# A change to a kernel

A Trainium2 kernel in raw Bass. Each change is traced through the code before it is run; then its result is given, and at the end why.

## The inputs

From the reference program:

~~~python
D_MODEL = 1024
BATCH = 1
SEQ = 256
DEPTH = 2
CHUNK = 64
N_META = 16
Q_BLOCK = 128
EPS = 1e-6
ROPE_THETA = 10000.0
RET_HEADS = 4
RET_QK_DIM = 128
RET_V_DIM = 128
RET_QK_W = RET_HEADS * RET_QK_DIM
RET_WIDTH = RET_HEADS * RET_V_DIM
MLA_HEADS = 4
MLA_NOPE = 128
MLA_ROPE = 64
MLA_V = 128
MLA_Q_RANK = 256
MLA_KV_RANK = 128
MLA_WIDTH = MLA_HEADS * MLA_V
MIX_WIDTH = RET_WIDTH + MLA_WIDTH
IN_SIZES = (RET_QK_W, RET_QK_W, RET_WIDTH, RET_WIDTH, MLA_Q_RANK, MLA_KV_RANK, MLA_ROPE)
D_IN = sum(IN_SIZES)
IN_SPLITS = tuple(int(s) for s in np.cumsum(IN_SIZES)[:-1])
D_FF = 3584
N_EXPERTS = 8
TOP_K = 2
N_DENSE = (DEPTH + 1) // 2
N_MOE = DEPTH // 2
kernel_name = "hybrid_retention_mla_moe_chunk_causal"
_drawn_inputs = setup_inputs
def setup_inputs(seed: int = 0) -> dict:
    key = jax.random.key(seed)
    ks = jax.random.split(key, 24)
    f32 = jnp.float32
    def nrm(k, shape, fan_in):
        return jax.random.normal(k, shape, f32) * (fan_in ** -0.5)
    def gain(k, shape):
        return 1.0 + 0.02 * jax.random.normal(k, shape, f32)
    return {
        "x": jax.random.normal(ks[0], (BATCH, SEQ, D_MODEL), f32),
        "meta_tokens": jax.random.normal(ks[1], (N_META, D_MODEL), f32),
        "attn_norm": gain(ks[2], (DEPTH, D_MODEL)),
        "w_in": nrm(ks[3], (DEPTH, D_MODEL, D_IN), D_MODEL),
        "q_norm": gain(ks[4], (DEPTH, MLA_Q_RANK)),
        "w_uq": nrm(ks[5], (DEPTH, MLA_Q_RANK, MLA_HEADS * (MLA_NOPE + MLA_ROPE)), MLA_Q_RANK),
        "kv_norm": gain(ks[6], (DEPTH, MLA_KV_RANK)),
        "w_ukv": nrm(ks[7], (DEPTH, MLA_KV_RANK, MLA_HEADS * (MLA_NOPE + MLA_V)), MLA_KV_RANK),
        "ret_out_gain": gain(ks[8], (DEPTH, RET_WIDTH)),
        "mla_out_gain": gain(ks[9], (DEPTH, MLA_WIDTH)),
        "w_out": nrm(ks[10], (DEPTH, MIX_WIDTH, D_MODEL), MIX_WIDTH),
        "ffn_norm": gain(ks[11], (DEPTH, D_MODEL)),
        "dense_w_gate": nrm(ks[12], (N_DENSE, D_MODEL, D_FF), D_MODEL),
        "dense_w_up": nrm(ks[13], (N_DENSE, D_MODEL, D_FF), D_MODEL),
        "dense_w_down": nrm(ks[14], (N_DENSE, D_FF, D_MODEL), D_FF),
        "router_w": nrm(ks[15], (N_MOE, D_MODEL, N_EXPERTS), D_MODEL),
        "moe_w_gate": nrm(ks[16], (N_MOE, N_EXPERTS, D_MODEL, D_FF), D_MODEL),
        "moe_w_up": nrm(ks[17], (N_MOE, N_EXPERTS, D_MODEL, D_FF), D_MODEL),
        "moe_w_down": nrm(ks[18], (N_MOE, N_EXPERTS, D_FF, D_MODEL), D_FF),
        "final_norm": gain(ks[19], (D_MODEL,)),
    }
def setup_inputs(seed=0):
    import zlib
    import numpy as np
    out = dict(_drawn_inputs(seed))
    spreads = {}
    factors = {'ret_out_gain': 4.641, 'final_norm': 8.163, 'q_norm': 3.572, 'ffn_norm': 3.396}
    for name, (base, spread) in spreads.items():
        noise = np.random.default_rng([zlib.crc32(name.encode()), seed]).standard_normal(out[name].shape)
        drawn = base * np.exp(spread * noise) if base else spread * noise
        out[name] = __import__('jax').numpy.asarray(drawn.astype(out[name].dtype))
    for name, factor in factors.items():
        out[name] = (out[name] * factor).astype(out[name].dtype)
    return out
~~~

## The kernel

This version passes the check below. Parts that the changes do not touch are left out, as marked.

~~~python
from contextlib import ExitStack
import numpy as np
import concourse.bass as bass
from concourse import mybir
F32 = mybir.dt.float32
F32R = mybir.dt.float32r
I32 = mybir.dt.int32
ALU = mybir.AluOpType
ACT = mybir.ActivationFunctionType
AX = mybir.AxisListType
P = 128
D = 1024
DK = D // P
META = 16
FRAMES = 256
L = META + FRAMES
CHUNK = 64
EPS = 1e-6
HEADS = 4
# ... lines 20 to 40 left out
MOE_AT = 2 * ATTN_UNITS + FFN_UNITS
N_UNITS = MOE_AT + EXPERTS * FFN_UNITS
MOE_CHUNKS = DFF // 512
U_UQ, U_UKV, U_RV, U_RG, U_T1, U_T2, U_WO = 6, 7, 8, 10, 12, 13, 14
G_ATTN, G_FFN, G_RET, G_MLA, G_Q, G_KV, G_COLS = 0, 16, 32, 40, 48, 52, 54
C_COS, C_SIN, C_COS64, C_SIN64 = 0, L, 2 * L, 3 * L
C_ID = 4 * L
C_TRI, C_SW, C_SW64, C_IOTA = C_ID + P, C_ID + 2 * P, C_ID + 3 * P, C_ID + 4 * P
C_LOW = C_IOTA + CAP
C_PACK = C_LOW + EXPERTS * EXPERTS
C_ROW = C_PACK + 7 * P // 4
C_COLS = C_ROW + HEADS * P
# ... lines 53 to 60 stand in the diff
N_ROPES = len(ROPES)
DIRECT = (U_UQ, U_UKV, U_T1, U_T2)
def ffn_order():
    order = [("g", 0), ("u", 0)]
    for c in range(1, CHUNKS):
        order += [("g", c), ("u", c), ("d", c - 1)]
    return order + [("d", CHUNKS - 1)]
def moe_order():
    order = [(kind, 0, i) for kind in "gu" for i in range(2)]
    for c in range(1, MOE_CHUNKS):
        order += [(kind, c, i) for kind in "gu" for i in range(2)] + [("d", c - 1, i) for i in range(2)]
    return order + [("d", MOE_CHUNKS - 1, i) for i in range(2)]
# ... lines 73 to 84 left out
def build(nc, stream, h0, gains, router_w, fnorm, consts, out):
    with ExitStack() as ctx:
        def sb(name, shape, dt=F32):
            return ctx.enter_context(nc.sbuf_tensor(name, shape, dt))
        def sem(name):
            return ctx.enter_context(nc.semaphore(name))
        ring = sb("ring", [P, SLOTS, UNIT])
        w_hi = sb("w_hi", [P, HSLOTS, UNIT], F32R)
        w_lo = sb("w_lo", [P, HSLOTS, UNIT], F32R)
        hT = sb("hT", [P, DK, L])
        sq = sb("sq", [P, 8 * L])
        sq3 = sq[:, :].rearrange("p (k t) -> p k t", k=8)
        scratch = sb("scratch", [P, SCRATCH])
        parts = sb("parts", [P, 24 * L], F32R)
        hi = parts[:, 0:8 * L].rearrange("p (k t) -> p k t", k=8)
# ... lines 100 to 105 stand in the diff
        ae_hi, ae_lo = [ae[:, 0, :], ae[:, 1, :]], [ae[:, 2, :], ae[:, 3, :]]
        g_sb = sb("g_sb", [P, G_COLS])
        c_sb = sb("c_sb", [P, C_COLS])
        rw_sb = sb("rw_sb", [P, DK, EXPERTS])
        rw_gain = sb("rw_gain", [P, DK, EXPERTS])
        ones = sb("ones", [P, P])[:, :]
        warm = sb("warm", [P, 1])
        eps_sb = sb("eps_sb", [P, 1])
        nmx = sb("nmx", [P, HEADS, 3])
        sums = sb("sums", [P, HEADS, 3])
        rounds_sb = sb("rounds_sb", [P, 1], I32)
        fn_sb = sb("fn_sb", [P, D])
# ... lines 118 to 125 left out
        qT, kT, rg = carve3(HEADS, L), carve3(HEADS, L), carve3(HEADS, L)
        qn, kn = carve3(HEADS, L), carve3(HEADS, L)
        rv, vm = carve3(3, 512), carve3(3, 512)
# ... lines 129 to 156 left out
        bank = [ctx.enter_context(nc.psum_tensor(f"bank{i}", [P, 512], F32)) for i in range(8)]
        slot_in = [sem(f"slot_in{i}") for i in range(SLOTS)]
        direct_used, split_hi, split_lo, w_used = sem("direct_used"), sem("split_hi"), sem("split_lo"), sem("w_used")
        hnf_ready, hi_ready, af_ready, mixf_ready, mix_hi = (
            sem("hnf_ready"), sem("hi_ready"), sem("af_ready"), sem("mixf_ready"), sem("mix_hi"))
# ... lines 162 to 169 left out
        sq_ready, ms_done, std_ready, hn_ready, h_added = (
            sem("sq_ready"), sem("ms_done"), sem("std_ready"), sem("hn_ready"), sem("h_added"))
# ... lines 172 to 177 left out
        silu_g, mix_ready, wo_done = sem("silu_g"), sem("mix_ready"), sem("wo_done")
# ... lines 179 to 210 left out
        def p_of(h):
            return sq[:, h * 2 * L:h * 2 * L + MASK + META]
# ... lines 213 to 215 left out
        def _(sp):
# ... lines 217 to 224 left out
            for half in range(2):
                sp.dma_start(hT[:, 4 * half:4 * half + 4, :], h0[:, 4 * half:4 * half + 4, :]).then_inc(x_in[half], 16)
# ... lines 227 to 264 left out
        def _(pool):
            nc.gpsimd.memset(ones, 1.0).then_inc(ones_set, 1)
# ... lines 267 to 274 left out
        def _(pe):
            used_up = []
            def release(i, inc):
                if inc is not None:
                    i.then_inc(inc, 1)
                elif used_up:
                    i.then_inc(*used_up.pop(0))
                return i
            def mm(dst, lhsT, rhs, start, stop, inc=None):
                return release(nc.tensor.matmul(dst, lhsT, rhs, start=start, stop=stop), inc)
            def turn(dst, src, inc=None):
                n = src.shape[0]
                return release(nc.tensor.transpose(dst, src, ident[0:n, 0:n]), inc)
            def mm3(dst, sta, mov, start, stop, inc=None):
# ... lines 289 to 294 stand in the diff
                    mm(norm_bank(n)[:, 0:L], ones, sq3[:, k, :], k == 0, k == DK - 1, ms_done if k == DK - 1 else None)
            def attention(layer):
                u0 = base_of(layer)
                def rot_bank(name, cols=L):
                    o = o_(name, layer)
                    if o >= 4:
                        pe.wait_ge(out_free, o - 3)
                    return bank[o % 4][:, 0:cols]
                def proj(name, unit, half):
                    dst = rot_bank(name)
                    w = [x.rearrange("p (k c) -> p k c", k=DK)[:, :, half * P:(half + 1) * P] for x in split(pe, u0 + unit)]
                    for k in range(DK):
                        mm3(dst, [x[:, k, :] for x in w], [hi[:, k, :], lo[:, k, :]], k == 0, k == DK - 1,
                            out_done if k == DK - 1 else None)
                    if half:
                        used_up.append((w_used, 1))
                def proj_first(names):
                    dst = [rot_bank(name) for name in names]
                    w = [x.rearrange("p (k c) -> p k c", k=DK) for x in split(pe, u0)]
                    for g, (k0, k1) in enumerate(GROUPS):
                        pe.wait_ge(hn_ready, 2 * layer * len(GROUPS) + g + 1)
                        for half in range(2):
                            for k in range(k0, k1):
                                mm3(dst[half], [x[:, k, half * P:(half + 1) * P] for x in w], [hi[:, k, :], lo[:, k, :]],
                                    k == 0, k == DK - 1, out_done if k == DK - 1 else None)
                    used_up.append((w_used, 1))
                def swap(r):
# ... lines 322 to 325 left out
                    mm(bank[4 + r % 2][:, 0:L], m, raw[:, r % 3, :], True, True, swap_done)
                def ones_sum(name, srcs):
                    dst = rot_bank(name)
                    for i, x in enumerate(srcs):
                        mm(dst, ones, x, i == 0, i == len(srcs) - 1, out_done if i == len(srcs) - 1 else None)
                def up_q(name, tile):
# ... lines 332 to 336 left out
                    for k in range(2):
                        mm(dst, w[:, k, tile * P:(tile + 1) * P], cq[:, k, :], k == 0, k == 1, out_done if k else None)
                def tok_rows(src, t):
                    p0, n = TILES[t]
                    return src[:, p0:p0 + n]
                def latent_scores(h):
# ... lines 343 to 349 left out
                    for t, (c0, n) in enumerate([(0, META + P), (META + P, L), (MASK, META)]):
                        d = dst[0:TILES[t][1], c0:c0 + n]
                        mm(d, tok_rows(qn[:, h, :], t), kn[:, h, 0:n], True, False)
                        mm(d, tok_rows(qpe[x:x + 64, h // 2, :], t), kpe[x:x + 64, 0:n], False, True,
                           sc_done if t == 2 else None)
                def pair(u):
                    if u == 0:
                        pe.wait_ge(swap_read, N_ROPES * (layer + 1))
                    elif u == 1:
                        pe.wait_ge(sc_free, HEADS * (layer + 1))
                    elif u < 6:
# ... lines 361 to 364 left out
                def prob_transposes(h):
# ... lines 366 to 368 left out
                    a, b, m = p[:, 0:META + P], p[:, META + P:MASK], p[0:META, MASK:MASK + META]
                    turn(x[:, 0:P], a[:, META:META + P])
                    turn(x[:, P:2 * P], b[:, META:META + P])
                    turn(x[:, 2 * P:3 * P], b[:, META + P:L])
                    turn(y[0:META, 0:META], m)
                    turn(y[0:META, META:META + P], a[:, 0:META])
                    turn(y[0:META, META + P:L], b[:, 0:META], pt_done)
                def retention_scores(h):
                    x, y = pair(HEADS + h)
                    mm(x[:, 0:2 * P], kT[:, h, META:META + P], qT[:, h, META:L], True, True)
                    mm(x[:, 2 * P:3 * P], kT[:, h, META + P:L], qT[:, h, META + P:L], True, True)
                    mm(y[0:META, 0:L], kT[:, h, 0:META], qT[:, h, :], True, True, rs_done)
                def weigh(name, u, vals):
                    h = u % HEADS
                    dst = rot_bank(name)
                    if u < HEADS:
                        pe.wait_ge(pt_free, HEADS * layer + h + 1)
                    else:
                        pe.wait_ge(decayed, HEADS * layer + h + 1)
                    if u == 0:
                        pe.wait_ge(out_free, o_("rv2", layer) + 1)
                    if u == 2 * HEADS - 1:
                        used_up.append((direct_used, 2))
                    c = slice(h * P, (h + 1) * P)
                    b = u % 2
                    mm(dst, vals[0:META, 2, c], STy[0:META, b, :], True, False)
                    mm(dst[:, META:L], vals[:, 0, c], STx[:, b, 0:2 * P], False, False)
                    mm(dst[:, META + P:L], vals[:, 1, c], STx[:, b, 2 * P:3 * P], False, True, out_done)
                def pack_sum(name, odd):
                    dst = rot_bank(name)
                    pe.wait_ge(out_free, o_("yR3" if odd else "yM3", layer) + 1)
                    for h in range(HEADS):
                        mm(dst, col(C_PACK + 96 - 32 * h), sq3[:, 2 * h + odd, :], h == 0, h == HEADS - 1,
                           out_done if h == HEADS - 1 else None)
                def spread(name):
# ... lines 404 to 406 left out
                    mm(dst, col(C_ROW + h * P), sq3[:, 2 * odd, :], True, True, out_done)
                proj_first(("ckv", "kpe"))
                proj("cq0", 1, 0)
                pe.wait_ge(const_in, 16)
                swap(0)
                proj("cq1", 1, 1)
                proj("q0", 2, 0)
# ... lines 414 to 416 left out
                for r, name in enumerate(ROPES[2:9], start=1):
                    proj(name, 2 + r // 2, r % 2)
# ... lines 419 to 422 left out
                for h in range(HEADS):
                    up_q(f"qn{h}", 2 + h)
# ... lines 425 to 429 left out
                for h in range(HEADS):
                    mm(rot_bank(f"kn{h}"), w[:, h * P:(h + 1) * P], ckv, True, True, out_done)
                for t in range(3):
                    dst = rot_bank(f"v{t}", 512)[0:TILES[t][1], :]
                    mm(dst, tok_rows(ckv, t), w[:, 512:1024], True, True, out_done)
# ... lines 435 to 437 left out
                for t in range(3):
                    p0 = TILES[t][0]
                    dst = rot_bank(f"rv{t}", 512)
                    for k in range(DK):
                        w = [x.rearrange("p (k c) -> p k c", k=4)[:, k % 4, :] for x in split(pe, u0 + U_RV + k // 4)]
                        mm3(dst, [hi[:, k, p0:p0 + P], lo[:, k, p0:p0 + P]], w, k == 0, k == DK - 1,
                            out_done if k == DK - 1 else None)
                    if t < 2:
                        latent_scores(2 + t)
                used_up.append((w_used, 2))
                prob_transposes(0)
                proj("g0", U_RG, 0)
                prob_transposes(1)
                weigh("yM0", 0, vm)
                proj("g1", U_RG, 1)
                prob_transposes(2)
                weigh("yM1", 1, vm)
                proj("g2", U_RG + 1, 0)
# ... lines 456 to 494 stand in the diff
                wo(5, latent, False)
                for d in range(6):
                    wo(d, retained, True)
                wo(6, [*latent, *retained], True)
                if layer == 0:
                    square_sum(1, range(5))
                else:
                    tokens(0)
# ... lines 503 to 508 stand in the diff
                added = 8 + DK * CHUNKS
                k0, k1 = (0, 6) if part == 0 else (6, 8)
                if part == 0:
                    pe.wait_ge(rw_ready, 1)
                for k in range(k0, k1):
                    pe.wait_ge(h_added, added + k + 1)
                    if k == 0:
                        pe.wait_ge(h_added, added + 6)
                    for t in range(2):
                        p0 = TILES[t][0]
                        mm(bank[t][:, 0:EXPERTS], hT[:, k, p0:p0 + P], rw_gain[:, k, :],
                           k == 0, k == DK - 1, lg_done if t == 1 and k == DK - 1 else None)
                for t in range(2):
                    p0 = TILES[t][0]
                    for i in range(4):
                        turn(bank[4 + 2 * part + t][:, i * P:(i + 1) * P], hT[:, part * 4 + i, p0:p0 + P],
                             tok_done if i == 3 else None)
            def dense():
                def gate_up(c):
                    if c >= 1:
                        pe.wait_ge(af_ready, c)
                    for j, kind in enumerate("gu"):
                        w = [x.rearrange("p (k c) -> p k c", k=DK) for x in split(pe, DENSE_AT + FFN_POS[kind, c])]
                        first = c == 0 and j == 0
                        for g, (k0, k1) in enumerate(GROUPS if first else [(0, DK)]):
                            if first:
                                pe.wait_ge(hn_ready, len(GROUPS) + g + 1)
                            for f in range(2):
                                for k in range(k0, k1):
                                    last = f == 1 and k == DK - 1 and j == 1
                                    mm3(bank[2 * j + f][:, 0:L], [x[:, k, f * P:(f + 1) * P] for x in w],
                                        [hi[:, k, :], lo[:, k, :]], k == 0, k == DK - 1, gu_done if last else None)
                        used_up.append((w_used, 1))
                def down(c):
                    w = [x.rearrange("p (f n) -> p f n", f=2) for x in split(pe, DENSE_AT + FFN_POS["d", c])]
                    pe.wait_ge(a_ready, c + 1)
                    for d in range(DK):
                        if c == CHUNKS - 1 and d == DK - 1:
                            square_sum(2, range(4))
                        if c or d >= 4:
                            pe.wait_ge(h_added, 8 + c * DK + d - 3)
                        for f in range(2):
                            mm3(bank[4 + d % 4][:, 0:L], [x[:, f, d * P:(d + 1) * P] for x in w],
                                [ad_hi[c % 2][:, f, :], ad_lo[c % 2][:, f, :]], f == 0, f == 1, d_done if f == 1 else None)
                    used_up.append((w_used, 1))
                gate_up(0)
                for c in range(1, CHUNKS):
                    gate_up(c)
# ... lines 557 to 562 stand in the diff
                b = bank[2]
                mm(b[:, 0:8], tri, sel[:, 0, :], True, True)
                mm(b[:, 8:16], ones, sel[:, 0, :], True, False)
                mm(b[:, 8:16], tri, sel[:, 1, :], False, True)
                mm(b[:, 16:24], ones, sel[:, 0, :], True, False)
                mm(b[:, 16:24], ones, sel[:, 1, :], False, True, pos_done)
            def gather(n):
                if isinstance(n, int):
                    pe.wait_ge(tok_free, 4)
                pe.wait_ge(g_ready, n + 1)
                for d in range(DK):
                    if isinstance(n, int) and d % 4 == 0:
                        pe.wait_ge(tokhn_ready, 2 * (d // 4) + 2)
                    for t in range(2):
                        mm(bank[7 - d // 4][:, (d % 4) * CAP:(d % 4 + 1) * CAP], hn_tok[:, t, d * P:(d + 1) * P],
                           G[:, t, :], t == 0, t == 1, gt_done if d % 4 == 3 and t == 1 else None)
            def scatter_out(it, j):
# ... lines 580 to 585 left out
                mm(bank[7 - half][:, :], GWT[:, t * P:(t + 1) * P], ye[:, half * 512:(half + 1) * 512],
                   True, True, sc_out)
            def expert(it):
# ... lines 589 to 592 left out
                def into(kind, c):
                    dst = bank[(0 if kind == "g" else 2) + c % 2]
                    for i in range(2):
                        w = [x.rearrange("p (k c) -> p k c", k=4) for x in ready((kind, c, i))]
                        for kk in range(4):
                            k = 4 * i + kk
                            last = k == DK - 1
                            mm3(dst[:, :], [x_hi[:, k, :], x_lo[:, k, :]], [x[:, kk, :] for x in w], k == 0, last,
# ... lines 601 to 609 left out
                def down(c):
                    for i in range(2):
# ... lines 612 to 614 left out
                        for ff in range(2):
                            f = 2 * i + ff
                            a = [x[c % 2][:, f * CAP:(f + 1) * CAP] for x in (ae_hi, ae_lo)]
                            for half in range(2):
                                end = c == MOE_CHUNKS - 1 and f == 3
                                mm3(bank[4 + half][:, :], a, [x[:, ff, half * 512:(half + 1) * 512] for x in w],
# ... lines 621 to 633 left out
                        pe.wait_ge(gwt_in, it + 1)
                        for t in range(2):
                            turn(bank[7][:, t * P:(t + 1) * P], GW[:, t, :], gwt_done if t else None)
                    turn_hidden(c - 1)
                    into("u", c)
                    if c == MOE_CHUNKS - 1:
                        pe.wait_ge(gwt_ready, it + 2)
                        pe.wait_ge(e_a, it * MOE_CHUNKS + c)
                        gather(it + 1)
                        turn_hidden(c)
                    down(c - 1)
                down(MOE_CHUNKS - 1)
# ... lines 646 to 651 stand in the diff
            routing()
            gather(0)
            pe.wait_ge(rounds_ready, 1)
            rounds = pe.value_load(rounds_sb[0:1, 0:1], min_val=1, max_val=2)
            with pe.Fori(0, rounds) as r:
                with pe.Fori(0, EXPERTS) as e:
                    expert(r * EXPERTS + e)
            its = rounds * EXPERTS
            for j in range(4):
                scatter_out(its, j)
        @block.scalar
        def _(act):
            A = nc.scalar.activation
            def high(n):
                arrived(act, UNIT_OF[n])
                if n >= HSLOTS:
                    act.wait_ge(w_used, n - HSLOTS + 1)
                A(w_hi[:, n % HSLOTS, :], slot(UNIT_OF[n]), ACT.Copy).then_inc(split_hi, 1)
            def norm(n, late=(), mid=(), after=()):
                act.wait_ge(ones_set, 4)
                for k in range(DK):
                    if late and k in (2, 4):
                        high(late[k // 2 - 1])
# ... lines 675 to 677 left out
                    else:
                        act.wait_ge(h_added, [0, 0, 8 + DK * (CHUNKS - 1)][n] + k + 1)
                    A(sq3[:, k, :], hT[:, k, :], ACT.Square).then_inc(sq_ready, 1)
                    if k == 5:
                        A(warm[:, :], eps_sb[:, :], ACT.Sqrt)
                act.wait_ge(ms_done, n + 1)
                A(std[:, 0, :], norm_bank(n)[:, 0:L], ACT.Sqrt, bias=eps_sb[:, 0:1], scale=1.0 / D).then_inc(std_ready, 1)
                for u in mid:
                    high(u)
                for k0, k1 in GROUPS:
                    act.wait_ge(hnf_ready, n * DK + k1)
                    A(hi[:, k0:k1, :], sq3[:, k0:k1, :], ACT.Copy).then_inc(hi_ready, 1)
                for u in after:
                    high(u)
            def attention(layer):
# ... lines 693 to 697 left out
                def keep(name, dst, rows=P, cols=L):
                    A(dst, src(name, rows, cols), ACT.Copy).then_inc(out_free, 1)
                def keep_square(name, dst, sq_dst):
                    s = src(name)
                    A(dst, s, ACT.Copy)
                    A(sq_dst, s, ACT.Square).then_inc(out_free, 1)
                def root(name, dst, n):
                    A(dst, src(name), ACT.Sqrt, bias=eps_sb[:, 0:1], scale=1.0 / n).then_inc(out_free, 1)
# ... lines 706 to 710 left out
                def exps(h):
                    act.wait_ge(p1_ready, HEADS * layer + h + 1)
                    p = p_of(h)
                    for t, (rows, c0, c1) in enumerate([(P, 0, META + P), (P, META + P, MASK), (META, MASK, MASK + META)]):
                        x = A(p[0:rows, c0:c1], p[0:rows, c0:c1], ACT.Exp, bias=nmx[0:rows, h, t:t + 1], scale=SCALE,
                              accum_out=sums[0:rows, h, t:t + 1])
                    x.then_inc(exp_done, 1)
                def tables(h):
                    act.wait_ge(pt_done, HEADS * layer + h + 1)
                    x, y = bank[4 + 2 * (h % 2)], bank[5 + 2 * (h % 2)]
                    A(STx[:, h % 2, :], x[:, 0:3 * P], ACT.Copy)
                    A(STy[0:META, h % 2, :], y[0:META, 0:L], ACT.Copy).then_inc(pt_free, 1)
                keep_square("ckv", ckv, sq3[:, 0, :])
                keep_raw("kpe")
                high(b + 3)
                keep_square("cq0", cq[:, 0, :], sq3[:, 1, :])
                keep_square("cq1", cq[:, 1, :], sq3[:, 2, :])
                high(b + 4)
# ... lines 729 to 731 left out
                for name in ROPES[2:]:
                    keep_raw(name)
                    if name in ("q1", "q3", "k1", "k3"):
                        high(b + 5 + ["q1", "q3", "k1", "k3"].index(name))
                for h in range(HEADS):
                    keep(f"qn{h}", qn[:, h, :])
                for h in range(HEADS):
                    keep(f"kn{h}", kn[:, h, :])
                for t, (_, rows) in enumerate(TILES):
# ... lines 741 to 743 left out
                for t, (_, rows) in enumerate(TILES):
                    keep(f"rv{t}", rv[0:rows, t, :], rows, 512)
                    if t < 2:
                        exps(2 + t)
                high(b + 9)
                for name in OUTS[OUTS.index("g0"):]:
                    h = int(name[-1]) if name[-1].isdigit() else 0
                    if name[0] == "g":
# ... lines 752 to 755 left out
                        elif h < 3:
                            tables(h + 1)
                    elif name[:2] == "yM":
                        keep_square(name, qn[:, h, :], sq3[:, 2 * h, :])
                    elif name[:2] == "yR":
                        keep_square(name, qT[:, h, :], sq3[:, 2 * h + 1, :])
                    elif name[0] == "b":
                        keep(name, std[:, h, :])
                    else:
                        root(name, sq3[:, 2 * (name == "sR"), :], P)
                    if name == "yM0":
# ... lines 767 to 778 stand in the diff
                    act.wait_ge(mixf_ready, 5 * layer + 2 + h)
                    A(hi[:, h, :], qT[:, h, :], ACT.Copy).then_inc(mix_hi, 1)
            def dense():
                for m, (kind, c) in enumerate(FFN_ORDER):
                    n = SPLIT_OF[DENSE_AT] + m + HSLOTS
                    if kind == "u":
                        act.wait_ge(gu_done, c + 1)
                        A(sil_dense[:, 0, :], bank[0][:, 0:L], ACT.Silu)
                        A(sil_dense[:, 1, :], bank[1][:, 0:L], ACT.Silu).then_inc(silu_done, 1)
                        act.wait_ge(af_ready, c + 1)
                        A(ad_hi[c % 2], a_dense, ACT.Copy).then_inc(a_hi_ready, 1)
                    if m < FFN_UNITS - 1:
                        high(n)
            def turn_copies():
                for part in range(2):
                    for t in range(2):
# ... lines 795 to 797 left out
                        A(acc[:, t, part * 512:(part + 1) * 512], src, ACT.Copy).then_inc(tok_copied, 1)
                        A(sq[:, n * 512:(n + 1) * 512], src, ACT.Square, accum_out=dev_tok[:, t, part:part + 1]).then_inc(tok_free, 1)
                        if n == 0:
                            A(warm[:, :], eps_sb[:, :], ACT.Sqrt)
                act.wait_ge(tok_sum, 1)
                A(dev_tok[:, :, 2:3], dev_tok[:, :, 2:3], ACT.Sqrt, bias=eps_sb[:, 0:1], scale=1.0 / D).then_inc(tok_std, 1)
            def scatter_copy(it):
                act.wait_ge(w_used, it * FFN_UNITS + MOE_SPLIT)
                A(ye[:, 0:512], bank[4][:, :], ACT.Copy)
                A(ye[:, 512:1024], bank[5][:, :], ACT.Copy).then_inc(ye_ready, 1)
            def take(n):
                for j in range(2):
                    act.wait_ge(gt_done, n * 2 + j + 1)
                    A(x_hi[:, 4 * j:4 * j + 4, :], bank[7 - j][:, :].rearrange("p (a b) -> p a b", a=4), ACT.Copy).then_inc(e_xhi, 1)
            def expert(it):
                def high_of(m):
# ... lines 814 to 816 left out
                    A(w_hi[:, n % HSLOTS, :], ring[:, u % SLOTS, :], ACT.Copy).then_inc(split_hi, 1)
                def hidden(c):
                    act.wait_ge(at_done, it * MOE_CHUNKS + c + 1)
                    A(ae_hi[c % 2], bank[6 if c < MOE_CHUNKS - 1 else 3][:, :], ACT.Copy).then_inc(e_ahi, 1)
                scatter_copy(it)
                high_of(AHEAD)
                for m, (kind, c, i) in enumerate(MOE_ORDER[:-1]):
                    if (kind, i) == ("u", 1):
                        act.wait_ge(e_gu, it * MOE_CHUNKS + c + 1)
                        A(sil_moe, bank[c % 2][:, :], ACT.Silu).then_inc(e_silu, 1)
# ... lines 827 to 839 left out
            high(MOE_SPLIT - 1)
            for n in range(AHEAD):
                high(MOE_SPLIT + n)
# ... lines 843 to 845 left out
            A(v12[:, :, 2:3], v12[:, :, 2:3], ACT.Exp).then_inc(gexp_out, 1)
# ... lines 847 to 855 left out
            for t in range(2):
                A(res[:, t, :], acc[:, t, :], ACT.Square, accum_out=fin[:, t, 0:1]).then_inc(fsq, 1)
            act.wait_ge(fsq, 2)
            A(fin[:, :, 1], fin[:, :, 0], ACT.Sqrt, bias=eps_sb[:, 0:1], scale=1.0 / D).then_inc(fstd, 1)
        @block.vector
        def _(dve):
# ... lines 862 to 871 left out
            def low(n):
                dve.wait_ge(split_hi, n + 1)
                V.tensor_tensor(w_lo[:, n % HSLOTS, :], slot(UNIT_OF[n]), w_hi[:, n % HSLOTS, :].bitcast(F32),
                                ALU.subtract).then_inc(split_lo, 1)
            def norm(n, after):
                dve.wait_ge(std_ready, n + 1)
                link(V.reciprocal(std[:, 0, :], std[:, 0, :]))
                g0 = (G_ATTN if n % 2 == 0 else G_FFN) + DK * (n // 2)
                def rest(g):
                    k0, k1 = GROUPS[g]
                    dve.wait_ge(hi_ready, n * len(GROUPS) + g + 1)
                    V.tensor_tensor(lo[:, k0:k1, :], sq3[:, k0:k1, :], hi[:, k0:k1, :].bitcast(F32),
                                    ALU.subtract).then_inc(hn_ready, 1)
                for g, (k0, k1) in enumerate(GROUPS):
                    for k in range(k0, k1):
                        V.scalar_tensor_tensor(out=sq3[:, k, :], in0=hT[:, k, :], scalar=gain(g0 + k), in1=std[:, 0, :],
# ... lines 888 to 890 left out
                    if n == 0 and g == 1:
                        low(0)
                rest(len(GROUPS) - 1)
                for u in after:
                    low(u)
            def attention(layer):
                u0 = base_of(layer)
                b = SPLIT_OF[u0]
                def rope(r):
# ... lines 900 to 902 left out
                    elif name.startswith("qpe"):
                        dst = qpe[:, int(name[3]), :]
                    else:
                        dst = (qT if name[0] == "q" else kT)[:, int(name[1]), :]
# ... lines 907 to 916 left out
                    V.tensor_tensor(dst, dst, rot, ALU.add).then_inc(rope_done, 1)
# ... lines 918 to 923 left out
                def mask_max(h):
# ... lines 925 to 927 left out
                    link(V.tensor_tensor(p[:, 0:MASK], ps[:, 0:MASK], mask, ALU.add))
                    V.tensor_copy(p[0:META, MASK:MASK + META], ps[0:META, MASK:MASK + META]).then_inc(sc_free, 1)
                    dve.wait_ge(sc_free, HEADS * layer + h + 1)
                    for t, (rows, c0, c1) in enumerate([(P, 0, META + P), (P, META + P, MASK), (META, MASK, MASK + META)]):
                        link(V.tensor_reduce(nmx[0:rows, h, t:t + 1], p[0:rows, c0:c1], axis=AX.X, op=ALU.max))
                    V.tensor_scalar(nmx[:, h, :], nmx[:, h, :], -SCALE, None, ALU.mult).then_inc(p1_ready, 1)
                def normalise(h):
                    dve.wait_ge(exp_done, HEADS * layer + h + 1)
                    link(V.reciprocal(sums[:, h, :], sums[:, h, :]))
                    p = p_of(h)
                    for t, (rows, c0, c1) in enumerate([(P, 0, META + P), (P, META + P, MASK), (META, MASK, MASK + META)]):
                        x = V.tensor_scalar(p[0:rows, c0:c1], p[0:rows, c0:c1], sums[0:rows, h, t:t + 1], None, ALU.mult)
                    x.then_inc(p2_ready, 1)
                def decay(h):
                    dve.wait_ge(rs_done, HEADS * layer + h + 1)
                    s = h % 2
                    t1, t2 = slot(u0 + U_T1), slot(u0 + U_T2)
                    V.tensor_tensor(STx[:, s, :], bank[4 + 2 * s][:, 0:3 * P], t1[:, h * DECAY:(h + 1) * DECAY], ALU.mult)
                    V.tensor_tensor(STy[0:META, s, :], bank[5 + 2 * s][0:META, 0:L], t2[0:META, h * L:(h + 1) * L],
# ... lines 947 to 955 stand in the diff
                rope(0)
                low(b + 3)
                latent_norm()
                low(b + 4)
                rope(1)
                low(b + 5)
                rope(2)
                rope(3)
                low(b + 6)
                rope(4)
                rope(5)
                low(b + 7)
                rope(6)
                rope(7)
                low(b + 8)
                for r in range(8, N_ROPES):
                    rope(r)
                dve.wait_ge(ones_set, 4)
                arrived(dve, u0 + U_T1)
                for h in range(HEADS):
                    mask_max(h)
                for h in range(HEADS):
                    normalise(h)
                low(b + 9)
                low(b + 10)
                low(b + 11)
                arrived(dve, u0 + U_T2)
                decay(0)
                decay(1)
# ... lines 985 to 991 stand in the diff
                    dve.wait_ge(out_free, o_(f"bM{h}", layer) + 1)
                    x = V.scalar_tensor_tensor(out=m, in0=m, scalar=gain(G_MLA + 4 * layer + h), in1=std[:, h, :],
                                               op0=ALU.mult, op1=ALU.mult)
                x.then_inc(mixf_ready, 1)
# ... lines 996 to 1001 stand in the diff
                    x = V.scalar_tensor_tensor(out=m, in0=m, scalar=gain(G_RET + 4 * layer + h), in1=rg[:, h, :],
                                               op0=ALU.mult, op1=ALU.mult)
                link(x)
                for h in range(HEADS):
                    dve.wait_ge(out_free, o_(f"bR{h}", layer) + 1)
                    V.tensor_tensor(qT[:, h, :], qT[:, h, :], std[:, h, :], ALU.mult).then_inc(mixf_ready, 1)
# ... lines 1008 to 1016 stand in the diff
                def add(c, ds):
                    for d in ds:
                        dve.wait_ge(d_done, c * DK + d + 1)
                        if d == 0:
                            dve.wait_ge(h_added, 8 + c * DK)
                        V.tensor_tensor(hT[:, d, :], hT[:, d, :], bank[4 + d % 4][:, 0:L], ALU.add).then_inc(h_added, 1)
                for m, (kind, c) in enumerate(FFN_ORDER):
                    n = SPLIT_OF[DENSE_AT] + m + HSLOTS
                    if kind == "u":
                        dve.wait_ge(silu_done, c + 1)
                        if c:
                            dve.wait_ge(a_ready, c)
                        V.tensor_tensor(a_dense[:, 0, :], bank[2][:, 0:L], sil_dense[:, 0, :], ALU.mult)
                        V.tensor_tensor(a_dense[:, 1, :], bank[3][:, 0:L], sil_dense[:, 1, :], ALU.mult).then_inc(af_ready, 1)
                        if c:
                            add(c - 1, range(4))
                        dve.wait_ge(a_hi_ready, c + 1)
                        V.tensor_tensor(ad_lo[c % 2], a_dense, ad_hi[c % 2].bitcast(F32), ALU.subtract).then_inc(a_ready, 1)
                        if c:
                            add(c - 1, range(4, 8))
                    if m < FFN_UNITS - 2:
                        low(n)
                add(CHUNKS - 1, range(DK))
            def routing():
                E = EXPERTS
# ... lines 1042 to 1047 left out
                low = col(C_LOW, E * E).rearrange("p (a b) -> p a b", a=E).unsqueeze(1).to_broadcast([P, 2, E, E])
# ... lines 1049 to 1051 left out
                link(V.tensor_tensor(cb, cb, low, ALU.mult))
                link(V.tensor_tensor(ca, ca, cb, ALU.add))
                link(V.tensor_reduce(rank, ca, axis=AX.X, op=ALU.add))
                link(V.tensor_scalar(sel, rank, 2.0, None, ALU.is_lt), sel_ready)
                V.tensor_scalar(far, sel, -4096.0, 4096.0, ALU.mult, ALU.add)
# ... lines 1057 to 1059 left out
                V.tensor_tensor(dev_tok[:, :, 2:3], dev_tok[:, :, 0:1], dev_tok[:, :, 1:2], ALU.add).then_inc(tok_sum, 1)
                dve.wait_ge(pos_done, 1)
                for t in range(2):
                    x = V.tensor_tensor(route[:, 0:E, t], far[:, t, :], bank[2][:, t * E:(t + 1) * E], ALU.add)
# ... lines 1064 to 1070 left out
                for half in range(2):
                    for t in range(2):
                        s = slice(half * 512, (half + 1) * 512)
# ... lines 1074 to 1076 left out
                V.tensor_scalar(rounds_sb[:, 0:1], cnt[:, 0:1], float(CAP), 1.0, ALU.is_gt, ALU.add).then_inc(rounds_ready, 1)
                for i, oh in ((0, oh1), (1, oh2)):
                    link(V.tensor_tensor(gate, oh, logit, ALU.mult))
                    link(V.tensor_reduce(v12[:, :, i:i + 1], gate, axis=AX.X, op=ALU.add))
                link(V.tensor_tensor(v12[:, :, 2:3], v12[:, :, 1:2], v12[:, :, 0:1], ALU.subtract))
# ... lines 1082 to 1088 left out
                link(V.tensor_scalar(v12[:, :, 3:4], v12[:, :, 2:3], 1.0, None, ALU.add))
                link(V.reciprocal(v12[:, :, 3:4], v12[:, :, 3:4]))
                link(V.tensor_tensor(v12[:, :, 2:3], v12[:, :, 2:3], v12[:, :, 3:4], ALU.mult))
                for t in range(2):
                    link(V.tensor_scalar(oh1[:, t, :], oh1[:, t, :], v12[:, t, 3:4], None, ALU.mult))
                    link(V.scalar_tensor_tensor(out=route[:, 0:E, 2 + t], in0=oh2[:, t, :], scalar=v12[:, t, 2:3], in1=oh1[:, t, :],
                                                op0=ALU.mult, op1=ALU.add))
                V.tensor_scalar(route[:, E, 0:2], route[:, 0, 0:2], -float(CAP), None, ALU.add)
# ... lines 1097 to 1101 left out
            def take(n):
                for j in range(2):
                    dve.wait_ge(e_xhi, n * 2 + j + 1)
                    d = slice(4 * j, 4 * j + 4)
                    x = V.tensor_tensor(x_lo[:, d, :], bank[7 - j][:, :].rearrange("p (a b) -> p a b", a=4),
                                        x_hi[:, d, :].bitcast(F32), ALU.subtract)
                x.then_inc(xg_ready, 1)
            def add_out(it, j):
# ... lines 1110 to 1112 left out
                V.tensor_tensor(a, a, bank[7 - half][:, :], ALU.add).then_inc(acc_added, 1)
            LINKS = 2
            def expert(it, e):
# ... lines 1116 to 1120 left out
                def low_of(m):
                    n, u = MOE_SPLIT + m, MOE_AT + m
                    dve.wait_ge(split_hi, it * FFN_UNITS + (n + 1))
                    V.tensor_tensor(w_lo[:, n % HSLOTS, :], ring[:, u % SLOTS, :], w_hi[:, n % HSLOTS, :].bitcast(F32),
                                    ALU.subtract).then_inc(split_lo, 1)
                def hidden(c):
                    dve.wait_ge(e_ahi, it * MOE_CHUNKS + c + 1)
                    V.tensor_tensor(ae_lo[c % 2], bank[6 if c < MOE_CHUNKS - 1 else 3][:, :], ae_hi[c % 2].bitcast(F32),
                                    ALU.subtract).then_inc(e_a, 1)
# ... lines 1130 to 1163 left out
            with dve.Fori(0, rounds) as r:
                with dve.Fori(0, EXPERTS) as e:
                    expert(r * EXPERTS + e, e)
                V.tensor_scalar(route[:, :, 0:2], route[:, :, 0:2], -float(CAP), None, ALU.add).then_inc(round_shifted, 1)
# ... lines 1168 to 1177 left out
def _tables():
# ... lines 1179 to 1190 left out
    c[:, C_TRI:C_TRI + P] = np.triu(np.ones((P, P)), 1)
# ... lines 1192 to 1200 left out
    c[:, C_LOW:C_PACK] = np.tril(np.ones((EXPERTS, EXPERTS)), -1).ravel()
# ... lines 1202 to 1209 left out
    for h in range(HEADS):
# ... lines 1211 to 1214 left out
        t2[:META, h * L:(h + 1) * L] = np.exp(gamma[h] * np.abs(a[None, :] - np.arange(META)[:, None])) * P ** -0.5
    block = np.where(j[:, None] // CHUNK >= j[None, :] // CHUNK, 0.0, -BIG)
    m = t1[:, HEADS * DECAY:]
    m[:, META:META + P] = block
    m[:, META + P + META + P:] = block
    return c, t1, t2
def kernel(**inputs):
# ... lines 1222 to 1230 left out
    for layer in range(2):
        at = 0 if layer == 0 else ATTN1_AT
        rq, rk, rv, rg, cq, ckv, kr = _np.split(x["w_in"][layer], [512, 1024, 1536, 2048, 2304, 2432], axis=1)
        units[at] = cols(_np.concatenate([ckv, kr, kr], axis=1))
        units[at + 1] = cols(cq)
        for i in range(2):
            units[at + 2 + i] = cols(rq[:, 256 * i:256 * (i + 1)])
            units[at + 4 + i] = cols(rk[:, 256 * i:256 * (i + 1)])
            units[at + U_RV + i] = rv[512 * i:512 * (i + 1)].reshape(4, P, 512).transpose(1, 0, 2).reshape(P, UNIT)
            units[at + U_RG + i] = cols(rg[:, 256 * i:256 * (i + 1)])
# ... lines 1241 to 1278 left out
~~~

## The check

Each version is built for the chip and then run in the instruction-level simulator with its race detector on. The run must end, and the outputs must be finite and agree with the reference within bounds. A version can fail by a data race, a semaphore race, a deadlock, NaN or inf, wrong values, a read of memory that it has not written, or a refusal by the build. The simulator fills memory that was never written with NaN and refuses most reads of bytes that still belong to an earlier tile.

## Change 1, to the kernel above

~~~diff
--- before.py
+++ after.py
@@ -53,8 +53,8 @@
 TILES = [(META, P), (META + P, P), (0, META)]
 OUTS = (["ckv", "kpe", "cq0", "cq1", "q0", "sckv", "scq", "q1", "q2", "q3", "k0", "k1", "k2", "k3",
          "qpe0", "qpe1", "qn0", "qn1", "qn2", "qn3", "kn0", "kn1", "kn2", "kn3", "v0", "v1", "v2",
-         "rv0", "rv1", "rv2", "g0", "yM0", "g1", "yM1", "g2", "yM2", "g3", "yM3", "sM", "yR0", "yR1", "bM0", "bM1", "yR2",
-         "bM2", "bM3", "yR3", "sR", "bR0", "bR1", "bR2", "bR3"])
+         "rv0", "rv1", "rv2", "g0", "yM0", "g1", "yM1", "g2", "yM2", "yM3", "yR0", "sM", "yR1", "yR2", "bM0", "bM1",
+         "yR3", "bM2", "bM3", "g3", "sR", "bR0", "bR1", "bR2", "bR3"])
 N_OUTS = len(OUTS)
 GROUPS = [(0, 1), (1, 2), (2, 4), (4, 6), (6, 8)]
 ROPES = ["kpe", "q0", "q1", "q2", "q3", "k0", "k1", "k2", "k3", "qpe0", "qpe1"]
@@ -100,6 +100,7 @@
         lo = parts[:, 8 * L:16 * L].rearrange("p (k t) -> p k t", k=8)
         ad = parts[:, 16 * L:24 * L].rearrange("p (b f t) -> p b f t", b=4, f=2)
         ad_hi, ad_lo = [ad[:, 0], ad[:, 1]], [ad[:, 2], ad[:, 3]]
+        mla_hi, mla_lo = [parts[:, a * L:(a + 4) * L].rearrange("p (k t) -> p k t", k=4) for a in (16, 20)]
         x_hi = parts[:, 0:DK * CAP].rearrange("p (k c) -> p k c", k=DK)
         x_lo = parts[:, DK * CAP:2 * DK * CAP].rearrange("p (k c) -> p k c", k=DK)
         ae = parts[:, 2 * DK * CAP:4 * DK * CAP].rearrange("p (b n) -> p b n", b=4)
@@ -289,6 +290,9 @@
                 mm(dst, sta[0], mov[0], start, False)
                 mm(dst, sta[1], mov[0], False, False)
                 mm(dst, sta[0], mov[1], False, stop, inc)
+            def keep_clock(count):
+                for _ in range(count):
+                    mm(bank[6][:, 0:P], ones, ones, True, True)
             def square_sum(n, ks):
                 for k in ks:
                     pe.wait_ge(sq_ready, DK * n + k + 1)
@@ -456,39 +460,40 @@
                 prob_transposes(3)
                 weigh("yM2", 2, vm)
                 retention_scores(0)
-                proj("g3", U_RG + 1, 1)
                 weigh("yM3", 3, vm)
                 retention_scores(1)
+                weigh("yR0", 4, rv)
                 pack_sum("sM", 0)
-                weigh("yR0", 4, rv)
                 retention_scores(2)
                 weigh("yR1", 5, rv)
                 retention_scores(3)
+                weigh("yR2", 6, rv)
                 spread("bM0")
                 spread("bM1")
-                weigh("yR2", 6, rv)
+                weigh("yR3", 7, rv)
                 spread("bM2")
                 spread("bM3")
-                weigh("yR3", 7, rv)
+                proj("g3", U_RG + 1, 1)
+                pack_sum("sR", 1)
                 def wo(d, heads, last):
                     w = [x.rearrange("p (k c) -> p k c", k=DK)[:, :, (d % 2) * P:(d % 2 + 1) * P]
                          for x in split(pe, u0 + U_WO + d // 2)]
                     for k in heads:
                         if d == 0 and k < HEADS:
                             pe.wait_ge(mix_ready, 5 * layer + 2 + k)
-                        mm3(bank[(d + 4) % 8][:, 0:L], [x[:, k, :] for x in w], [hi[:, k, :], lo[:, k, :]],
+                        m = [x[:, k % 4, p0:L] for x in ((hi, lo) if k < HEADS else (mla_hi, mla_lo))]
+                        mm3(bank[(d + 4) % 8][:, p0:L], [x[:, k, :] for x in w], m,
                             k == 4, last and k == 3, wo_done if last and k == 3 else None)
                     if last and d % 2:
                         used_up.append((w_used, 1))
+                p0 = 0 if layer == 0 else META
                 latent, retained = range(4, 8), range(4)
                 pe.wait_ge(decayed, HEADS * (layer + 1))
                 pe.wait_ge(mix_ready, 5 * layer + 1)
-                wo(0, latent, False)
-                pack_sum("sR", 1)
-                wo(1, latent, False)
+                for d in range(3):
+                    wo(d, latent, False)
                 for h in range(HEADS):
                     spread(f"bR{h}")
-                wo(2, latent, False)
                 wo(3, latent, False)
                 pe.wait_ge(out_free, (layer + 1) * N_OUTS)
                 wo(4, latent, False)
@@ -503,6 +508,7 @@
                 wo(7, [*latent, *retained], True)
                 if layer == 0:
                     square_sum(1, range(5, DK))
+                    keep_clock(16)
                 else:
                     tokens(1)
             def tokens(part):
@@ -557,6 +563,7 @@
                     down(c - 1)
                 down(CHUNKS - 1)
                 square_sum(2, range(4, DK))
+                keep_clock(16)
             def routing():
                 pe.wait_ge(sel_ready, 1)
                 pe.wait_ge(h_added, 16 + DK * CHUNKS)
@@ -646,6 +653,7 @@
                 assert not used_up
             pe.wait_ge(ones_set, 4)
             square_sum(0, range(DK))
+            keep_clock(24)
             attention(0)
             dense()
             attention(1)
@@ -767,12 +775,11 @@
                         high(b + 10)
                     elif name == "yM1":
                         high(b + 11)
-                    elif name == "yM3":
+                    elif name == "bM3":
+                        act.wait_ge(mixf_ready, 5 * layer + 1)
+                        A(mla_hi, qn[:, :, :], ACT.Copy).then_inc(mix_hi, 1)
+                    elif name == "sR":
                         high(b + 12)
-                    elif name == "yR3":
-                        act.wait_ge(mixf_ready, 5 * layer + 1)
-                        A(hi[:, 4:8, :], qn[:, :, :], ACT.Copy).then_inc(mix_hi, 1)
-                    elif name == "sR":
                         act.wait_ge(out_free, o_("g3", layer) + 1)
                         A(rg[:, :, :], rg[:, :, :], ACT.Silu).then_inc(silu_g, 1)
                 for h in range(HEADS):
@@ -947,9 +954,11 @@
                                     ALU.mult).then_inc(decayed, 1)
                 def rest(j):
                     dve.wait_ge(mix_hi, 5 * layer + j + 1)
-                    s = slice(4, 8) if j == 0 else slice(j - 1, j)
-                    full = qn[:, :, :] if j == 0 else qT[:, j - 1:j, :]
-                    V.tensor_tensor(lo[:, s, :], full, hi[:, s, :].bitcast(F32), ALU.subtract).then_inc(mix_ready, 1)
+                    if j == 0:
+                        dst, full, high_part = mla_lo, qn[:, :, :], mla_hi
+                    else:
+                        dst, full, high_part = lo[:, j - 1, :], qT[:, j - 1, :], hi[:, j - 1, :]
+                    V.tensor_tensor(dst, full, high_part.bitcast(F32), ALU.subtract).then_inc(mix_ready, 1)
                 for n in range(1, HSLOTS) if layer == 0 else ():
                     low(n)
                 dve.wait_ge(const_in, 16)
@@ -985,7 +994,6 @@
                 dve.wait_ge(out_free, o_("sM", layer) + 1)
                 V.reciprocal(sq3[:, 0, :], sq3[:, 0, :]).then_inc(pack_ready, 1)
                 decay(2)
-                low(b + 12)
                 decay(3)
                 for h in range(HEADS):
                     m = qn[:, h, :]
@@ -996,6 +1004,7 @@
                 rest(0)
                 dve.wait_ge(out_free, o_("sR", layer) + 1)
                 V.reciprocal(sq3[:, 2, :], sq3[:, 2, :]).then_inc(pack_ready, 1)
+                low(b + 12)
                 dve.wait_ge(silu_g, layer + 1)
                 for h in range(HEADS):
                     m = qT[:, h, :]
@@ -1008,9 +1017,10 @@
                     if h:
                         rest(h)
                 rest(HEADS)
+                p0 = 0 if layer == 0 else META
                 for d in range(DK):
                     dve.wait_ge(wo_done, DK * layer + d + 1)
-                    V.tensor_tensor(hT[:, d, :], hT[:, d, :], bank[(d + 4) % 8][:, 0:L], ALU.add).then_inc(h_added, 1)
+                    V.tensor_tensor(hT[:, d, p0:L], hT[:, d, p0:L], bank[(d + 4) % 8][:, p0:L], ALU.add).then_inc(h_added, 1)
                     if d in (2, 4) or (d == 6 and layer == 1):
                         low(b + 12 + d // 2)
             def dense():
~~~

### Trace

1. The hunks in order.
- `OUTS` is reordered: yM3, yR0, sM, yR1, yR2, bM0, bM1, yR3, bM2, bM3, g3, sR, bR0..3.
- `mla_hi`, `mla_lo` are new views of `parts`, columns 16L..20L and 20L..24L.
- `keep_clock` adds ones-by-ones matmuls into `bank[6][:, 0:P]`.
- The PE tail of attention follows the new order. `wo` reads `mla_hi/mla_lo` for k >= 4 and columns `p0:L`; `sR` moves before `wo(0)`.
- `keep_clock` calls: 24 after `square_sum(0)`, 16 after `square_sum(1)` and 16 after `square_sum(2)`.
- ACT: the latent high copy moves to bM3; `high(b + 12)` moves from yM3 to sR.
- DVE: `rest` has new destinations, `low(b + 12)` moves after the second reciprocal, and the residual add covers `p0:L`.

2. Does the PE issue order equal `OUTS`? The first 14 names take 0..13, and yM2 is 35. Then yM3 36, yR0 37, sM 38, yR1 39, yR2 40, bM0 41, bM1 42, yR3 43, bM2 44, bM3 45, g3 46, sR 47, bR 48..51, total 52 as before. PE issues yM3, yR0, sM, yR1, yR2, bM0, bM1, yR3, bM2, bM3, g3, sR, then bR0..3 inside the `wo` run. ACT iterates `OUTS` itself. Counts and banks (`o % 4`) agree.

3. Can `STx/STy` be overwritten early? `weigh` uses slot u % 2 and `decay(h)` writes slot h % 2. decay(0) needs rs_done 1, issued after yM2 (slot 0). decay(1) needs rs_done 2, after yM3 (slot 1). decay(2) needs rs_done 3, after yR0. decay(3) needs rs_done 4, after yR1. Per the Trainium skill's tensor engine page, MATMULs complete in program order, so each increment covers the slot's last reader.

4. Are qT and the squares safe? yRh lands in `qT[:, h, :]`; retention_scores(h) is always issued before weigh yRh, and no later score reads that h. Its square goes to `sq3[:, 2h+1]`, whose probabilities were transposed earlier. `root` for sM writes `sq3[:, 0]` after its `out_done`, hence after pack_sum read it. For sR, `sq3[:, 2]` was last read by the sM sum. No clash.

5. Deadlock around sM? yR0 needs decayed 1, which needs only rs(0). sM needs out_free 37 (yM3). DVE does decay(0), decay(1), then waits out_free 39, which ACT reaches through yM3, yR0, sM. yR2 needs decayed 3: decay(2) follows the sM reciprocal and rs_done 3. bM0 needs the pack increment, already given. yR3 needs decayed 4: rs(3) precedes yR2. sR needs out_free 44. All of these advance.

6. Deadlock at bM3? ACT runs `keep("bM3")`, giving out_free 46, and only then waits `mixf_ready` 5*layer+1. DVE increments that after the four bM waits, the last for 46. ACT then gives mix_hi 5*layer+1 and DVE runs `rest(0)`. PE meanwhile issues g3 (needs out_free 43) and sR. No ring is formed.

7. Weight slots. Dense and attention offsets imply HSLOTS = 3, as `low(b + 3)` follows `range(1, HSLOTS)`. Split units: b+8 and b+9 are RG, b+10..b+13 are WO. `high(b + 12)` waits w_used b+10, that is the b+9 unit finished after g3. `proj("g3")` appends `(w_used, 1)`; the next matmul without an increment is h = 0 of pack_sum sR, which pops it. ACT reaches this high after reading sR, so the wait is met. At the old place, yM3, it would have waited on g3 for ever; the move closes that. DVE's `low(b + 12)` waits split_hi and comes after the reciprocal, before silu_g; ACT issues the high before Silu. PE first needs b+12 at wo(4). wo(0)..wo(3) need only b+10 and b+11. The SP lines are left out, but the earlier version took unit b+12 before yR3 released the direct units, so its arrival does not depend on that release.

8. direct_used: weigh with u = 7 appends `(direct_used, 2)` and its own first mm pops it. That follows decay(3).

9. hi/lo versus g3. g3 now reads `hi[:, k]` and `lo[:, k]` for all k after bM3. Does the latent copy destroy them? It writes `mla_hi` at columns 16L..20L, disjoint from hi (0..8L) and lo (8L..16L). The retained copies into `hi[:, h]` come after ACT consumed g3's `out_done`; `lo` follows `mix_hi`. Safe.

10. mla views alias `ad`. In layer 0 the views are written by ACT and DVE before `wo` reads them, guarded by mix_ready 5*layer+1. Dense overwrites with `ad_hi` after gu_done 1, which follows every `wo`. In layer 1, ACT writes after consuming out_done values later than the last `down`; DVE follows mix_hi. The MoE views lie in the region below 4*DK*CAP and are filled only after later matmuls. Types are F32R written by ACT and DVE, as before.

11. `std`: bR0 overwrites `std[:, 0]` used by bM. PE waits mix_ready 5*layer+1 before the bR spreads, and `rest(0)` follows the bM multiplies. The bR spreads also wait for the second pack reciprocal through `spread`, whose wait line is left out.

12. `p0`: in PE's attention the rv loop leaves another p0, but `p0 = 0 if layer == 0 else META` runs before any wo call; `tok_rows` and `tokens` have their own. Layer 1 leaves meta columns of hT stale. Later readers use `TILES[0]` and `TILES[1]`, columns 16..271, for both router and transposes. PSUM columns 16..271 are written and read alike, and the first matmul for each d starts at k == 4. wo(0..3) use banks 4..7 after decayed 4*(layer+1); wo(4) onward uses banks 0..3 after all out_free.

13. keep_clock on bank 6. Could DVE still be reading it? After `square_sum(1)`, sq_ready 16 implies h_added 8, covering d = 2's add from bank 6. After `square_sum(2)`, sq_ready 24 implies the last chunk's adds of d = 2 and 6. At the start nothing else uses it. Could it hit ACT's read of `norm_bank(n)`? That definition is left out; n = 2 must lie in 0..3, since its sum runs while down still uses 4..7. For n = 0 and 1 the printed lines show no bank 6. Later writers of bank 6 are PE first. `ones` is guarded by ones_set 4. Its increment-free matmuls could pop `used_up`, but the square sums already popped the entry, and a late pop would still be truthful.

14. `rest`: dst, full and high_part are each [P, L] or [P, 4, L], matching. mix_hi and mix_ready still total five per layer.

15. Weighing: no fault is found. The riskiest new accesses are the bank 6 filler, closed for DVE by the sq_ready waits with the norm bank unseen, and the late g3 with its weight slot, closed by the pop in pack_sum sR. The forecast is a pass.

Verdict before the run: it passes the check (chance of passing: 85 in 100).

### Result

The version passed the check.

## Why change 1 passed

A near version failed with a data race:

~~~text
RaceCondition: Single-core race (core 0)
WRITE(parts) without proper synchronization with prior op READ(parts) which is PE instruction #603, but this WRITE is only synchronized with PE instructions through #589.
Prior Instruction I-1816 :  PE Matmult out=[dt.float32@bank2_set:[[512, 128], [1, 272]]] in=[dt.float32r@parts_set+1088:[[6528, 128], [1, 272]], dt.float32r@w_lo_set+1152:[[6144, 128], [1, 128]]] start_tensor_calc=False stop_tensor_calc=False tile_size=(128, 128) tile_position=(0, 0) 
[cut]
~~~

From that version to this one:

~~~diff
--- before.py
+++ after.py
@@ -101,4 +101,5 @@
         ad = parts[:, 16 * L:24 * L].rearrange("p (b f t) -> p b f t", b=4, f=2)
         ad_hi, ad_lo = [ad[:, 0], ad[:, 1]], [ad[:, 2], ad[:, 3]]
+        mla_hi, mla_lo = [parts[:, a * L:(a + 4) * L].rearrange("p (k t) -> p k t", k=4) for a in (16, 20)]
         x_hi = parts[:, 0:DK * CAP].rearrange("p (k c) -> p k c", k=DK)
         x_lo = parts[:, DK * CAP:2 * DK * CAP].rearrange("p (k c) -> p k c", k=DK)
@@ -481,5 +482,6 @@
                         if d == 0 and k < HEADS:
                             pe.wait_ge(mix_ready, 5 * layer + 2 + k)
-                        mm3(bank[(d + 4) % 8][:, p0:L], [x[:, k, :] for x in w], [hi[:, k, p0:L], lo[:, k, p0:L]],
+                        m = [x[:, k % 4, p0:L] for x in ((hi, lo) if k < HEADS else (mla_hi, mla_lo))]
+                        mm3(bank[(d + 4) % 8][:, p0:L], [x[:, k, :] for x in w], m,
                             k == 4, last and k == 3, wo_done if last and k == 3 else None)
                     if last and d % 2:
@@ -776,5 +778,5 @@
                     elif name == "bM3":
                         act.wait_ge(mixf_ready, 5 * layer + 1)
-                        A(hi[:, 4:8, :], qn[:, :, :], ACT.Copy).then_inc(mix_hi, 1)
+                        A(mla_hi, qn[:, :, :], ACT.Copy).then_inc(mix_hi, 1)
                     elif name == "sR":
                         high(b + 12)
@@ -953,7 +955,9 @@
                 def rest(j):
                     dve.wait_ge(mix_hi, 5 * layer + j + 1)
-                    s = slice(4, 8) if j == 0 else slice(j - 1, j)
-                    full = qn[:, :, :] if j == 0 else qT[:, j - 1:j, :]
-                    V.tensor_tensor(lo[:, s, :], full, hi[:, s, :].bitcast(F32), ALU.subtract).then_inc(mix_ready, 1)
+                    if j == 0:
+                        dst, full, high_part = mla_lo, qn[:, :, :], mla_hi
+                    else:
+                        dst, full, high_part = lo[:, j - 1, :], qT[:, j - 1, :], hi[:, j - 1, :]
+                    V.tensor_tensor(dst, full, high_part.bitcast(F32), ALU.subtract).then_inc(mix_ready, 1)
                 for n in range(1, HSLOTS) if layer == 0 else ():
                     low(n)
~~~

The easiest place to break is the gate projection `g3`, which this change moves after `bM3`. It reads `hi[:, k, :]` and `lo[:, k, :]` for all eight k. In `OUTS`, `bM3` is 45 and `g3` is 46, so when ACT makes the latent high part at `bM3` it has consumed PE results only through `bM3`. What keeps it right is `A(mla_hi, qn[:, :, :], ACT.Copy)`: it writes columns 16L to 20L of `parts`, while `hi` and `lo` end at 16L.

The near version wrote `hi[:, 4:8, :]` there. Its message fits. The PE read is at `parts_set+1088`, which is 4 × 272, so `hi[:, 4, :]`. Offset 1152 in `w_lo` is 4 × 256 + 128: k = 4, half 1. Bank 2 is 46 % 4. That is `g3`'s second `mm3` product at k = 4, the 14th matmul of `g3`, and 589 + 14 = 603. The writer is not printed; it is likely that ACT copy.

The kernel before the change also wrote `hi[:, 4:8, :]`, but at `yR3`, with `g3` earlier in `OUTS` and so already consumed. The deciding rule comes from the message: a write must be synchronised with the earlier PE read.

The trace in hindsight. The forecast was right. Step 9 decided it: it asked whether the latent copy destroys what the late `g3` reads, and closed it with the disjoint columns of `mla_hi`. Step 10 closed the aliasing with `ad`. Step 7 (the SP loads), step 11 (the wait in `spread`) and step 13 (`norm_bank`) rested partly on left-out lines. The pass settles those doubts for the simulator; it shows nothing about the chip (not run).

To carry over. When a matmul group is moved later in the PE order, list every operand it reads and check that each engine overwriting those bytes is ordered after that group's completion, directly or through another engine, or writes to other columns.
